# A change to a kernel

A Trainium2 kernel in raw Bass. Each change is traced through the code before it is run; then its result is given, and at the end why.

## The inputs

From the reference program:

~~~python
D_MODEL = 1024
BATCH = 1
SEQ = 512
DEPTH = 2
N_HEADS = 8
Q_LORA = 256
KV_LORA = 128
QK_NOPE = 64
QK_ROPE = 32
QK_DIM = QK_NOPE + QK_ROPE
V_DIM = 64
ATTN_WIDTH = N_HEADS * V_DIM
ROPE_THETA = 10000.0
Q_BLOCK = 128
D_SSM = 512
GROUP_CH = 16
N_GROUPS = D_SSM // GROUP_CH
STATE = 64
DT_MIN = 0.001
DT_MAX = 0.1
D_FF = ((8 * D_MODEL + 3 * 256 - 1) // (3 * 256)) * 256
IN_COLS = Q_LORA + KV_LORA + QK_ROPE + D_SSM + 2 * D_MODEL
EPS = 1e-6
kernel_name = "mla_s5_gated_hybrid_encoder"
_drawn_inputs = setup_inputs
def setup_inputs(seed: int = 0) -> dict:
    key = jax.random.key(seed)
    ks = jax.random.split(key, 32)
    def nrm(k, shape, fan_in):
        return jax.random.normal(k, shape, jnp.float32) * (fan_in ** -0.5)
    def gain(k, shape):
        return 1.0 + 0.02 * jax.random.normal(k, shape, jnp.float32)
    L = DEPTH
    n_idx = jnp.arange(STATE, dtype=jnp.float32)
    lam_re = -0.5 + 0.01 * jax.random.normal(ks[15], (L, 2, N_GROUPS, STATE), jnp.float32)
    lam_im = math.pi * n_idx + 0.01 * jax.random.normal(ks[16], (L, 2, N_GROUPS, STATE), jnp.float32)
    log_dt = jax.random.uniform(ks[17], (L, 2, N_GROUPS), jnp.float32,
                                minval=math.log(DT_MIN), maxval=math.log(DT_MAX))
    return {
        "x": jax.random.normal(ks[0], (BATCH, SEQ, D_MODEL), jnp.float32),
        "norm1_g": gain(ks[1], (L, D_MODEL)),
        "w_in": nrm(ks[2], (L, D_MODEL, IN_COLS), D_MODEL),
        "q_lat_g": gain(ks[3], (L, Q_LORA)),
        "w_uq": nrm(ks[4], (L, Q_LORA, N_HEADS * QK_DIM), Q_LORA),
        "kv_lat_g": gain(ks[5], (L, KV_LORA)),
        "w_uk": nrm(ks[6], (L, KV_LORA, N_HEADS * QK_NOPE), KV_LORA),
        "w_uv": nrm(ks[7], (L, KV_LORA, N_HEADS * V_DIM), KV_LORA),
        "q_norm_g": gain(ks[8], (L, QK_DIM)),
        "k_norm_g": gain(ks[9], (L, QK_DIM)),
        "w_attn_up": nrm(ks[10], (L, ATTN_WIDTH, D_MODEL), ATTN_WIDTH),
        "ssm_lam_re": lam_re,
        "ssm_lam_im": lam_im,
        "ssm_log_dt": log_dt,
        "ssm_b_re": nrm(ks[11], (L, 2, N_GROUPS, STATE, GROUP_CH), 2 * GROUP_CH),
        "ssm_b_im": nrm(ks[12], (L, 2, N_GROUPS, STATE, GROUP_CH), 2 * GROUP_CH),
        "ssm_c_re": nrm(ks[13], (L, 2, N_GROUPS, GROUP_CH, STATE), 2 * STATE),
        "ssm_c_im": nrm(ks[14], (L, 2, N_GROUPS, GROUP_CH, STATE), 2 * STATE),
        "ssm_d": jax.random.normal(ks[18], (L, D_SSM), jnp.float32),
        "w_glu": nrm(ks[19], (L, D_SSM, 2 * D_MODEL), D_SSM),
        "w_o": nrm(ks[20], (L, D_MODEL, D_MODEL), D_MODEL),
        "norm2_g": gain(ks[21], (L, D_MODEL)),
        "w_ffn_gate": nrm(ks[22], (L, D_MODEL, D_FF), D_MODEL),
        "w_ffn_up": nrm(ks[23], (L, D_MODEL, D_FF), D_MODEL),
        "w_ffn_down": nrm(ks[24], (L, D_FF, D_MODEL), D_FF),
    }
def setup_inputs(seed=0):
    import zlib
    import numpy as np
    out = dict(_drawn_inputs(seed))
    spreads = {}
    factors = {'norm1_g': 7.756,
     'q_lat_g': 8.0,
     'kv_lat_g': 8.0,
     'q_norm_g': 8.0,
     'k_norm_g': 8.0,
     'ssm_lam_re': 8.0,
     'ssm_b_re': 3.269,
     'ssm_b_im': 3.287,
     'ssm_c_re': 3.261,
     'ssm_c_im': 3.247,
     'norm2_g': 2.679}
    for name, (base, spread) in spreads.items():
        noise = np.random.default_rng([zlib.crc32(name.encode()), seed]).standard_normal(out[name].shape)
        drawn = base * np.exp(spread * noise) if base else spread * noise
        out[name] = jnp.asarray(drawn.astype(out[name].dtype))
    for name, factor in factors.items():
        out[name] = (out[name] * factor).astype(out[name].dtype)
    return out
~~~

## The kernel

This version passes the check below. Parts that the changes do not touch are left out, as marked.

~~~python
from contextlib import ExitStack
import numpy as np
import concourse.bass as bass
from concourse import mybir
ALU = mybir.AluOpType
ACT = mybir.ActivationFunctionType
AX = mybir.AxisListType
F32 = mybir.dt.float32
F32R = mybir.dt.float32r
P = 128
D_MODEL, SEQ, DEPTH = 1024, 512, 2
HEADS, QK, NOPE, ROPE, VD = 8, 96, 64, 32, 64
# ... lines 13 to 17 left out
KT = D_MODEL // P
TT = SEQ // P
# ... lines 20 to 22 left out
PAIRS = HEADS // 2
UNITS = 2 * TT
FB = D_FF // P
CHUNK = P // GCH
NCH = SEQ // CHUNK
BLOCKS = D_SSM // P
# ... lines 29 to 34 left out
S_U, S_LAT, S_GATE, S_ATT, S_UP, S_GLU, S_WO, S_FFN = 0, 4, 8, 24, 28, 32, 40, 48
# ... lines 36 to 40 left out
PREP_AT = tuple(9 + 5 * b for b in range(BLOCKS))
# ... lines 42 to 48 left out
C32 = BLOCKS * C8
PAR = 3 * C32 + 2 * C32 * GCH
# ... lines 51 to 53 left out
QKV = 2 * (QK + NOPE + VD)
QKC = 2 * (QK + NOPE)
# ... lines 56 to 58 left out
TRN = 2 * C8 * NCH
# ... lines 60 to 66 left out
def build(nc, xT, stream, gcols, gqk, grows, dskip, params, cmat, rope, ident_in, out):
    with ExitStack() as ctx:
# ... lines 69 to 140 left out
        rdec = sb("rdec", [P, DEPTH, C32])
# ... lines 142 to 144 left out
        for i in range(2):
# ... lines 146 to 149 left out
            U.append(r.take(f"U{i}", [P, BG, NCH]))
# ... lines 151 to 153 left out
        RV = r.take("RV", [P, 2, C8 * NCH])
        RT = r.take("RT", [P, 2, C8 * NCH])
        r.at += 1024
        S = r.take("S", [P, 2, C8, NCH])
        LZ = r.take("LZ", [P, TT, LAT])
        dec = r.take("dec", [P, C8, NCH])
        uT = [Region(main_at + 9216 + 4 * SEQ * i).take(f"uT{i}", [P, CHUNK, NCH]) for i in range(2)]
        Yt = SS
        ffn_top = XGB + 4 * SEQ * (2 * HB + 7)
        rot, pwc, pwi, BB, Call, Kf, work, CPp, par, small, pwr, TRa = ([] for _ in range(12))
        for l in range(DEPTH):
            ra = Region(ffn_top if l else KT * SEQ * 4)
            BB.append(ra.take(f"BB{l}", [P, 2, C32, 2 * GCH]))
            Call.append(ra.take(f"Call{l}", [P, BLOCKS, 2, C8 * GCH]))
            pwi.append(ra.take(f"pwi{l}", [P, 2, C32, CHUNK]))
# ... lines 169 to 176 left out
            rot.append(ra.take(f"rot{l}", [P, 3, C32]))
            pwc.append(ra.take(f"pwc{l}", [P, 2, C32, NPW]))
            if l == 0:
                work.append(Region(main_at).take(f"work{l}", [P, 2, C8 * NPW * GCH]))
                rb = Region(set_at[0])
                TRa.append(Region(set_at[0] + 4 * INT).take(f"TRa{l}", [P, 2, C32, NCH]))
            else:
                ra = Region(0)
                work.append(ra.take(f"work{l}", [P, 2, C8 * NPW * GCH]))
                TRa.append(Region(ra.at).take(f"TRa{l}", [P, 2, C32, NCH]))
# ... lines 187 to 190 left out
            small.append(rb.take(f"small{l}", [P, 26, C32]))
            if l == 0:
                assert rb.at <= set_at[0] + 4 * INT
                rb = Region(set_at[0] + 4 * INT + 8 * C32 * NCH)
            pwr.append(rb.take(f"pwr{l}", [P, 2, C32, NPW]))
        r = Region(0)
        qkv = [r.take(f"qkv{hp}", [P, TT, QKV]) for hp in range(PAIRS)]
# ... lines 198 to 213 left out
        qks = [Region(r.at + 4 * PAIRS * SEQ * i).take(f"qks{i}", [P, TT, QKC]) for i in range(2)]
# ... lines 215 to 218 left out
        yT = r.take("yT", [P, BLOCKS, CHUNK, NCH])
# ... lines 220 to 230 left out
        u_scr = nc.dram_tensor("u_scr", [BLOCKS, CHUNK, P, NCH], F32).ap()
        y_scr = nc.dram_tensor("y_scr", [BLOCKS, CHUNK, P, NCH], F32).ap()
# ... lines 233 to 247 left out
        slab_done = sem("slab_done")
# ... lines 249 to 266 left out
        gate_free = sem("gate_free")
# ... lines 268 to 283 left out
        y_copied = sem("y_copied")
# ... lines 285 to 287 left out
        qkv_copied = sem("qkv_copied")
        vh_ready = sem("vh_ready")
        v_ready = sem("v_ready")
        qk_sq = sem("qk_sq")
        qk_sqa = sem("qk_sqa")
        qk_ss = sem("qk_ss")
        qk_rms = sem("qk_rms")
        qk_inv = sem("qk_inv")
# ... lines 296 to 300 left out
        qkT_ready = sem("qkT_ready")
# ... lines 302 to 333 left out
        tr_ready = sem("tr_ready")
# ... lines 335 to 338 left out
        toep_loaded = [sem(f"toep_loaded{i}") for i in range(2)]
        v_taken = sem("v_taken")
        x_part = sem("x_part")
        xsq_ready = sem("xsq_ready")
        xl_ready = sem("xl_ready")
        glu_free = sem("glu_free")
        V_BANK = (4, 2)
        LAT_BANK = ((2, 3, 4), (4, 5, 2))
# ... lines 347 to 355 stand in the diff
            def raw(n):
                if n >= RAWS:
                    sp.wait_ge(slab_done, RING + n - RAWS + 1)
                sp.dma_start(raw_slab(n), stream[n]).then_inc(raw_loaded[n % RAWS], 16)
            def staged_slab(g):
                if g >= RAW + STAGES:
                    sp.wait_ge(wl_ready, g - STAGES + 1 - RAW)
                i = (g - RAW) % STAGES
# ... lines 364 to 380 left out
            def store_turns():
                sp.wait_ge(tr_ready, 1)
                for r in range(2):
                    at = CPN + r * C8 * NCH
                    sp.dma_start(ctd_scr[0, :, :, at:at + C8 * NCH].rearrange("b p q -> p b q"),
                                 TRa[0][:, r].rearrange("p (b c) k -> p b (c k)", b=BLOCKS)).then_inc(tr_stored, 16)
# ... lines 387 to 400 left out
            for k in range(KT):
# ... lines 402 to 406 left out
                if k == 5:
                    raw(1)
            raw(2)
# ... lines 410 to 412 left out
            for n in range(3, RAW - 2):
                raw(n)
            store_cp(0)
            raw(RAW - 2)
            staged_slab(RAW)
            staged_slab(RAW + 1)
            raw(RAW - 1)
# ... lines 420 to 448 left out
        def _(pool):
# ... lines 450 to 452 left out
            def remainder(n):
                s = n % RING
                pool.wait_ge(wh_ready, n + 1 - RAW)
                pool.wait_ge(slab_done, n + 1)
                pool.tensor_tensor(wl[:, s, :], stage[:, (n - RAW) % STAGES, :], wh[:, s, :].bitcast(F32),
                                   ALU.subtract).then_inc(wl_ready, 1)
            for l in range(0, DEPTH):
                if l == 0:
                    pool.wait_ge(wl_ready, S_ATT - RAW)
                for n in range(0 if l else S_ATT, S_UP):
# ... lines 463 to 469 stand in the diff
                                       ast[:, hp, 0, :].rearrange("p (t h) -> p t h", h=2)[:, :, :, None]
                                       .broadcast_to([P, TT, 2, QK]), ALU.mult)
                    pool.drain()
                q1, q2 = QW[:, :, :, NOPE:NOPE + HALF], QW[:, :, :, NOPE + HALF:QK]
                def rotated_products():
                    cs = [ctab[:, c, :, None, :].broadcast_to([P, TT, 2, HALF]) for c in range(4)]
                    for o, a, w in ((0, q1, cs[0]), (1, q2, cs[1]), (2, q2, cs[2]), (3, q1, cs[3])):
                        pool.tensor_tensor(rt[:, o], a, w, ALU.mult)
# ... lines 478 to 482 left out
                def v_rest(hp):
                    pool.wait_ge(vh_ready, PAIRS * l + hp + 1)
                    pool.tensor_tensor(vv[hp % 2][:, :, 1:3, :],
                                       qkv[hp][:, :, QKC:QKV].rearrange("p t (h q) -> p t h q", h=2),
                                       vv[hp % 2][:, :, 0::3, :].bitcast(F32), ALU.subtract).then_inc(v_ready, 1)
                def normed_keys(hp):
                    inv = ast[:, hp, 1, :].rearrange("p (t h) -> p t h", h=2)
                    pool.wait_ge(qkT_ps, 4 * (PAIRS * l + hp))
                    pool.tensor_tensor(KW_[:, :, :, 0:NOPE],
                                       qkv[hp][:, :, 2 * QK:QKC].rearrange("p t (h q) -> p t h q", h=2),
                                       inv[:, :, :, None].broadcast_to([P, TT, 2, NOPE]), ALU.mult)
                    pool.tensor_tensor(KW_[:, :, :, NOPE:QK], KR[:, :, None, :].broadcast_to([P, TT, 2, ROPE]),
                                       inv[:, :, :, None].broadcast_to([P, TT, 2, ROPE]), ALU.mult)
# ... lines 496 to 534 left out
        def _(act):
            def copy(o, i, **kw):
                return act.activation(o, i, ACT.Copy, **kw)
            def split(l, n):
# ... lines 539 to 541 left out
                act.wait_ge(slab_done, g + 1)
# ... lines 543 to 549 left out
            def gain_slab(n):
# ... lines 551 to 554 left out
                first, count = (2 * (n - S_LAT), 2) if S_LAT <= n < S_GATE else (0, KT)
                for i in range(count):
                    part = raw_slab(n)[:, i * w:(i + 1) * w]
                    last = copy(part, part, scale=gcol[:, first + i:first + i + 1])
# ... lines 559 to 573 left out
            def step_sizes(l):
                act.wait_ge(par_loaded, 16 * l + 16)
                act.activation(small[l][:, 0, :], par[l][:, 2 * C32:3 * C32], ACT.Exp).then_inc(dt_ready, 1)
# ... lines 577 to 597 left out
            def store_turns(l):
                act.wait_ge(tr_ready, l + 1)
                for r in range(2):
                    at = CPN + r * C8 * NCH
                    act.dma_start(ctd_scr[l, :, :, at:at + C8 * NCH].rearrange("b p q -> p b q"),
                                  TRa[l][:, r].rearrange("p (b c) k -> p b (c k)", b=BLOCKS)).then_inc(tr_stored, 16)
# ... lines 604 to 646 left out
            def output_y(l, b):
                act.wait_ge(y_done, BLOCKS * l + b + 1)
                if BLOCKS * l + b:
                    act.wait_ge(y_sent, 16 * (BLOCKS * l + b))
                copy(Yt[:].rearrange("p (q g k) -> p g q k", g=2, k=NCH),
                     ps[:, 6:8, 0:PG * NCH].rearrange("p g (q k) -> p g q k", k=NCH)).then_inc(y_copied, 1)
                if b + 2 < BLOCKS:
                    load_u(l, b + 2)
                    load_readout(l, b + 2)
                    load_taps(l, b + 2)
                act.wait_ge(y_copied, BLOCKS * l + b + 1)
                act.dma_start(y_scr[b].rearrange("s (c g) k -> (s c) (g k)", g=BG), Yt[:]).then_inc(y_sent, 16)
            def turned_latents(l, c):
                act.wait_ge(latT_ps, LC * l + c + 1)
                at = GCOLS * l + 2 * KT + c
                copy(latTh[:, c, :], ps[:, LAT_BANK[l][c], :], scale=gcol[:, at:at + 1]).then_inc(latTh_ready, 1)
            def prepare(l, at):
                if at == 0:
                    load_gains(l)
                    load_params(l)
                if at == 1:
                    step_sizes(l)
# ... lines 669 to 675 stand in the diff
                        input_map(l, b, 0, 2)
                    if at == first + 4:
                        input_map(l, b, 1, 2)
                        store_input_map(l, b)
                        store_cp(l, b)
                    if at == first + 5:
                        taps(l, b)
                    if at == first + 7:
                        store_taps(l, b)
            for l in range(0, DEPTH):
# ... lines 686 to 703 left out
                if l:
                    act.wait_ge(slab_done, RING + SLABS * l)
# ... lines 706 to 736 left out
                act.wait_ge(slab_done, RING + SLABS * l + S_LAT + 4)
# ... lines 738 to 752 left out
                def gate_out(g):
                    act.wait_ge(gate_free, 2 * KT * l + g + 3)
                    act.activation(gates[:, g, :], gates[:, g, :], ACT.Sigmoid).then_inc(gate_done, 1)
                if l == 0:
# ... lines 757 to 798 left out
                    output_y(0, 0)
                    gate_out(10)
                    gate_out(11)
                    output_y(0, 1)
# ... lines 803 to 808 left out
                    output_y(0, 2)
                    turned_latents(0, 0)
                    turned_latents(0, 1)
                    gate_out(14)
                    turned_latents(0, 2)
                    gate_out(15)
                    output_y(0, 3)
                else:
                    for g in range(2 * KT):
# ... lines 818 to 825 stand in the diff
                        if g == 8:
                            turned_latents(l, 2)
                            output_y(l, 3)
                        if g >= 2:
                            gate_out(g - 2)
                    gate_out(2 * KT - 2)
                    gate_out(2 * KT - 1)
                split(l, S_ATT + AHEAD)
                def raw(i):
                    act.wait_ge(qkv_ps, PAIRS * TT * l + i + 1)
                    copy(qkv[i // TT][:, i % TT, :], ps[:, qkv_bank(i), 0:QKV]).then_inc(qkv_copied, 1)
                def root(first, last):
                    act.wait_ge(qk_ss, PAIRS * l + last)
                    act.activation(ast[:, first:last], ast[:, first:last], ACT.Sqrt, bias=eps[:], scale=1.0 / QK).then_inc(qk_rms, 1)
                def v_high(hp):
# ... lines 841 to 846 left out
                    copy(vv[hp % 2][:, :, 0::3, :], qkv[hp][:, :, QKC:QKV].rearrange("p t (h q) -> p t h q", h=2))\
                        .then_inc(vh_ready, 1)
                def turned(hp, i):
                    n = PAIRS * l + hp
                    c, bank = (TURN if hp else TURN_FIRST)[i]
# ... lines 852 to 866 left out
                        act.wait_ge(o_added, 2 * n - 1 + h)
                    else:
                        act.wait_ge(q_ready, n + 2)
                        act.wait_ge(k_normed, n + 2)
                    copy(oth[h * VD:(h + 1) * VD, :], ps[(1 - h) * VD:(2 - h) * VD, 4 + h, :]).then_inc(o_other, 1)
                def output(hp):
                    n = PAIRS * l + hp
                    act.wait_ge(o_scaled, n + 1)
# ... lines 875 to 892 stand in the diff
                    if 2 <= a < STEPS + 2:
                        v = a - 2
                        act.wait_ge(pT_ps, at - 1)
                        if v >= 4 and v % 2 == 0:
                            act.wait_ge(pv_done, 4 * PAIRS * l + v // 2 - 1)
                        copy(pTh[:, v // 2 % 2, :, v % 2 * P:(v % 2 + 1) * P],
                             ps[:, 2 + v % 2, :].rearrange("p (t q) -> p t q", q=P)).then_inc(pTh_ready, 1)
                    if a < STEPS:
# ... lines 901 to 908 left out
                    if a == 4:
                        root(2, PAIRS)
# ... lines 911 to 942 left out
                for i in range(0, KT // 4):
                    for j in range(4):
                        m = 4 * i + j
                        split(l, S_GLU + AHEAD + m)
                        act.wait_ge(slab_done, RING + SLABS * l + S_GLU + 1 + m)
# ... lines 948 to 959 left out
                for h, (first, count) in enumerate(HALVES):
                    for k in range(count):
                        for j in range(2):
                            split(l, S_HALF[h] + AHEAD + 2 * k + j)
                        at = FB * l + first + k + 1
# ... lines 965 to 988 left out
        def _(dve):
            tt, ts, stt, cp = dve.tensor_tensor, dve.tensor_scalar, dve.scalar_tensor_tensor, dve.tensor_copy
            MUL, ADD, SUB = ALU.mult, ALU.add, ALU.subtract
            def complex_product(o, a, b, t):
                tt(o[0], a[0], b[0], MUL)
                tt(o[1], a[0], b[1], MUL)
                tt(t[0], a[1], b[1], MUL)
                tt(t[1], a[1], b[0], MUL)
                dve.drain()
                tt(o[0], o[0], t[0], SUB)
                return tt(o[1], o[1], t[1], ADD)
            for s, n in ((gate_free, 2), (up_free, 4), (glu_free, 2), (xm_ready, 4), (x2_ready, 2), (ffn_free, 2)):
                dve.sem_inc(s, n)
# ... lines 1002 to 1015 left out
            def angles(l):
                f = lambda i, n=1: field(l, i, n)
                lre, lim = par[l][:, 0:C32], par[l][:, C32:2 * C32]
# ... lines 1019 to 1038 left out
            def scales(l):
                f = lambda i, n=1: field(l, i, n)
                lre, lim = par[l][:, 0:C32], par[l][:, C32:2 * C32]
# ... lines 1042 to 1062 left out
            def powers(l):
                w_ = work[l]
# ... lines 1065 to 1068 left out
                for m in (1, 2, 4):
                    w = [pwr[l][:, r, :, m:m + 1].broadcast_to([P, C32, m]) for r in range(2)]
                    a = [pwr[l][:, r, :, 1:m + 1] for r in range(2)]
                    o = [pwr[l][:, r, :, m + 1:2 * m + 1] for r in range(2)]
                    t = [w_[:, r, 0:C32 * m].rearrange("p (c m) -> p c m", m=m) for r in range(2)]
                    complex_product(o, a, w, t)
                    dve.drain()
            def input_matrix(l):
                Bv = par[l][:, 3 * C32:PAR].rearrange("p (r c g) -> p r c g", r=2, c=C32)
                w = [field(l, 22 + 2 * r)[:, :, None].broadcast_to([P, C32, GCH]) for r in range(2)]
                t = [work[l][:, r, 0:C32 * GCH].rearrange("p (c g) -> p c g", g=GCH) for r in range(2)]
                complex_product([BB[l][:, 0, :, 0:GCH], BB[l][:, 1, :, 0:GCH]], [Bv[:, 0], Bv[:, 1]], w, t)
# ... lines 1081 to 1090 left out
            def input_powers(l, b, part):
# ... lines 1092 to 1095 left out
                t = [work[l][:, r, 0:C8 * P].rearrange("p (c s g) -> p c s g", s=CHUNK, g=GCH) for r in range(2)]
                a = [BB[l][:, r, cols, None, 0:GCH].broadcast_to(sh) for r in range(2)]
                w = [pwi[l][:, r, cols, :, None].broadcast_to(sh) for r in range(2)]
                if part == 0:
                    if b >= ahead:
                        dve.wait_ge(in_stored[(b - ahead) % 2], 16 * (2 * l + (b - ahead) // 2 + 1))
                    elif l and b == 0:
                        dve.wait_ge(tr_stored, 32 * l + 32)
                    tt(o[0], a[0], w[0], MUL)
                    tt(o[1], a[0], w[1], MUL)
                    tt(t[0], a[1], w[1], MUL)
                    tt(t[1], a[1], w[0], MUL)
                else:
# ... lines 1109 to 1114 stand in the diff
                    cp(TR[:, 0, :, 0], rot[l][:, 2, :])
                    cp(TR[:, 1, :, 0], rot[l][:, 1, :])
                    dve.drain()
                for m in ms:
                    w = [TR[:, r, :, m - 1:m].broadcast_to([P, C32, m]) for r in range(2)]
                    a = [TR[:, r, :, 0:m] for r in range(2)]
                    o = [TR[:, r, :, m:2 * m] for r in range(2)]
                    t = [work[l][:, r, 0:C32 * m].rearrange("p (c m) -> p c m", m=m) for r in range(2)]
                    last = complex_product(o, a, w, t)
                    if 2 * m == NCH:
                        last.then_inc(tr_ready, 1)
                    dve.drain()
            def output_powers(l, b, part):
# ... lines 1128 to 1131 left out
                w = [pwc[l][:, r, cols, :, None].broadcast_to(sh) for r in range(2)]
                a = [Call[l][:, b, r, :].rearrange("p (c g) -> p c g", g=GCH)[:, :, None, :].broadcast_to(sh)
                     for r in range(2)]
                t = [work[l][:, r, :].rearrange("p (c s g) -> p c s g", s=NPW, g=GCH) for r in range(2)]
# ... lines 1136 to 1140 left out
                else:
# ... lines 1142 to 1148 left out
                    tt(c0, c0, work[l][:, 0, :], SUB)
                    stt(c1, c1, -1.0, work[l][:, 1, :], MUL, SUB).then_inc(cp_ready, 1)
                dve.drain()
            def direct_taps(l, b):
# ... lines 1153 to 1155 left out
                tt(KD[:], identm[:, None, P:P + GCH].broadcast_to([P, 2, GCH]),
                   dsk[:, BLOCKS * l + b, :][:, :, None].broadcast_to([P, 2, GCH]), MUL)
# ... lines 1158 to 1163 left out
            def prepare(l, at):
                if at == 1:
                    angles(l)
                if at == 3:
                    scales(l)
                    powers(l)
                if at == 4:
                    input_matrix(l)
                if at == 5:
                    ordered_powers(l)
# ... lines 1174 to 1181 stand in the diff
                for b, first in enumerate(PREP_AT):
                    if at == first:
                        input_powers(l, b, 0)
                    if at == first + 1:
                        input_powers(l, b, 1)
                        output_powers(l, b, 0)
                    if at == first + 2:
                        output_powers(l, b, 1)
            for l in range(0, DEPTH):
# ... lines 1191 to 1208 left out
                for j in range(4):
                    dve.wait_ge(slab_done, RING + SLABS * l + S_U + j + 1)
# ... lines 1211 to 1225 left out
                def gate(g):
                    dve.wait_ge(slab_done, RING + SLABS * l + S_GATE + g + 1)
                    tt(gates[:, g, :], ps[:, gate_bank(l, g), :], RS[:], MUL).then_inc(gate_free, 1)
                def latents():
# ... lines 1230 to 1232 left out
                    tt(kr, kr, grow[:, 1:2, :].broadcast_to([P, TT, ROPE]), MUL)
# ... lines 1234 to 1244 left out
                    for o, trig, g in ((0, cos, 0), (1, sin, 1), (2, cos, 1), (3, sin, 0)):
                        tt(ctab[:, o, :, :], trig, grow[:, 0:1, g * HALF:(g + 1) * HALF].broadcast_to([P, TT, HALF]), MUL)
                    dve.drain().then_inc(latn_ready, 1)
                def states(b):
                    i = b % 2
                    TR = turns_of(CPTR[i])
                    done = BLOCKS * l + b
                    cp(dec[:], rdec[:, l, C8 * b:C8 * b + C8][:, :, None].broadcast_to([P, C8, NCH]))
# ... lines 1253 to 1256 left out
                    T0, T1 = (TR[:, r].rearrange("p c k -> p (c k)") for r in range(2))
# ... lines 1258 to 1276 left out
                    if b == 0:
# ... lines 1278 to 1280 left out
                        dve.memset(S[:, :, 1::2, NCH - 1], 0.0)
                    for r, op in ((0, SUB), (1, ADD)):
                        a, b_ = (w.rearrange("p (c k) -> p c k", k=NCH) for w in (RV[:, r, :], RT[:, 1 - r, :]))
                        tt(S[:, r, 0::2, 1:NCH], a[:, 0::2, 0:NCH - 1], b_[:, 0::2, 0:NCH - 1], op)
                        last = tt(S[:, r, 1::2, 0:NCH - 1], a[:, 1::2, NCH - 2::-1], b_[:, 1::2, NCH - 2::-1], op)
# ... lines 1286 to 1292 left out
                def remainder(n):
                    s = n % RING
                    dve.wait_ge(wh_ready, n + 1 - RAW)
                    dve.wait_ge(slab_done, n + 1)
                    tt(wl[:, s, :], stage[:, (n - RAW) % STAGES, :], wh[:, s, :].bitcast(F32), SUB).then_inc(wl_ready, 1)
                if l == 0:
# ... lines 1299 to 1301 left out
                    turns(0, (1, 2, 4, 8))
# ... lines 1303 to 1314 left out
                    turns(0, (16,))
# ... lines 1316 to 1322 left out
                    turns(0, (32,))
# ... lines 1324 to 1367 left out
                    turned_latents(0)
                    turned_latents(1)
                    gate(8)
                    turned_latents(2)
                    for g in range(9, 2 * KT):
                        gate(g)
                def squares(hp):
                    for t in range(TT):
# ... lines 1376 to 1387 stand in the diff
                                      AX.X, ADD)
                    dve.drain()
# ... lines 1390 to 1396 stand in the diff
                    inv = ast[:, hp, 1, :].rearrange("p (t h) -> p t h", h=2)
                    tt(KW_[:, :, :, 0:NOPE], qkv[hp][:, :, 2 * QK:QKC].rearrange("p t (h q) -> p t h q", h=2),
                       inv[:, :, :, None].broadcast_to([P, TT, 2, NOPE]), MUL)
                    tt(KW_[:, :, :, NOPE:QK], KR[:, :, None, :].broadcast_to([P, TT, 2, ROPE]),
                       inv[:, :, :, None].broadcast_to([P, TT, 2, ROPE]), MUL).then_inc(k_normed, 1)
                def turned(hp, i):
                    n = PAIRS * l + hp
                    c, bank = (TURN if hp else TURN_FIRST)[i]
                    dve.wait_ge(qkTh_ready, 4 * n + (i + 1))
                    stt(qkTl[hp % 2][:, c, :], ps[0:QK, bank, :], gcol2[:, c // 2:c // 2 + 1],
                        qkTh[hp % 2][:, c, :].bitcast(F32), MUL, SUB).then_inc(qkT_ready, 1)
# ... lines 1408 to 1412 left out
                    dve.wait_ge(o_other, 2 * n + h + 1)
                    tt(of[half, :], ps[half, 4 + h, :], oth[half, :], ADD).then_inc(o_added, 1)
                def scaled(hp):
                    dve.wait_ge(r_copied, PAIRS * l + hp + 1)
                    dve.drain()
                    tt(of[:], of[:], Rn[:], MUL).then_inc(o_scaled, 1)
                def output(hp):
                    dve.wait_ge(oh_ready, PAIRS * l + hp + 1)
# ... lines 1421 to 1432 stand in the diff
                    if a < STEPS:
                        e = a % DEEP
                        dve.wait_ge(score_ps, at + 1)
                        dve.reduce_max(nmx[:, e:e + 1], ps[:, a % 2, :], AX.X, negate=True).then_inc(max_ready, 1)
                    if a >= UNITS and u == 3:
# ... lines 1438 to 1445 stand in the diff
                        dve.wait_ge(exp_ready, at)
                        dve.reciprocal(prc[:, (hp - 1) % 2, :], psm[:, (hp - 1) % 2, :]).then_inc(prc_ready, 1)
                    if 2 <= a < STEPS + 2:
                        v = a - 2
                        o = (slice(None), v // 2 % 2, slice(None), slice(v % 2 * P, (v % 2 + 1) * P))
                        dve.wait_ge(pTh_ready, at - 1)
                        tt(pTl[o], ps[:, 2 + v % 2, :].rearrange("p (t q) -> p t q", q=P),
                           pTh[o].bitcast(F32), SUB).then_inc(pT_ready, 1)
# ... lines 1454 to 1463 left out
                for j in range(4):
                    dve.wait_ge(slab_done, RING + SLABS * l + S_UP + j + 1)
# ... lines 1466 to 1487 left out
                for i in range(0, KT // 4):
                    for j in range(4):
                        m = 4 * i + j
                        dve.wait_ge(slab_done, RING + SLABS * l + S_WO + 1 + m)
# ... lines 1492 to 1499 left out
                for h, (first, count) in enumerate(HALVES):
                    for k in range(count):
                        b = k % 2
                        at = FB * l + first + k + 1
                        dve.wait_ge(slab_done, RING + SLABS * l + S_HALF[h] + 2 * k + 1)
                        tt(act1[:, b, :], ps[:, 4 + 2 * b, :], RS[:], MUL).then_inc(gn_ready, 1)
                        dve.wait_ge(slab_done, RING + SLABS * l + S_HALF[h] + 2 * k + 2)
# ... lines 1507 to 1515 left out
                    for m in range(KT):
# ... lines 1517 to 1519 left out
                        else:
                            dve.wait_ge(slab_done, RING + SLABS * l + S_DOWN[h] + count * (m + 1) // 8)
# ... lines 1522 to 1530 left out
        def _(pe):
# ... lines 1532 to 1561 left out
            pe.sem_inc(slab_done, RING)
            def prepare(l, at):
                for b, first in enumerate(PREP_AT):
                    if at == first + 3:
# ... lines 1566 to 1568 left out
                    if at == first + 4:
                        input_map(l, b, 1, 2)
                    if at == first + 5:
                        pe.wait_ge(inT_ready, 2 * (BLOCKS * l + b) + 2)
                        taps(l, b)
            for l in range(0, DEPTH):
# ... lines 1575 to 1583 left out
                for j in range(4):
# ... lines 1585 to 1598 left out
                    last.then_inc(slab_done, 1)
# ... lines 1600 to 1610 left out
                for j in range(4):
# ... lines 1612 to 1623 left out
                    last.then_inc(slab_done, 1)
                pe.wait_ge(u_taken, 4 * l + 4)
                def gate(g):
                    ready(S_GATE + g)
                    if l and g in (2, 3):
                        pe.wait_ge(lat_rms, l + 1)
                    elif l and g in (4, 5):
                        pe.wait_ge(gate_free, 2 * KT * l + g - 1)
                    else:
                        pe.wait_ge(gate_free, 2 * KT * l + g + 1)
                    for k in range(KT):
                        last = projected(ps[:, gate_bank(l, g), :], S_GATE + g, k, k == 0, k == KT - 1)
                    last.then_inc(slab_done, 1)
                def inputs(b):
# ... lines 1638 to 1641 left out
                    for q in range(PG):
                        for d in range(2):
                            c = 2 * q + d
                            for r in range(2):
                                for gi in range(2):
                                    rhs = U[i][:, 2 * q + gi, ::-1] if d else U[i][:, 2 * q + gi, :]
                                    last = pe.matmul(ps[gi * STATE:(gi + 1) * STATE, V_BANK[l] + r, c * NCH:(c + 1) * NCH],
# ... lines 1649 to 1651 left out
                def outputs(b):
# ... lines 1653 to 1656 left out
                    if b:
                        pe.wait_ge(y_copied, BLOCKS * l + b)
                    for gi in range(2):
                        for q in range(PG):
                            pe.matmul(ps[:, 6 + gi, q * NCH:(q + 1) * NCH], Toep[i][:, 2 * q + gi, :], U[i][:, 2 * q + gi, :],
                                      start=(q == 0), stop=False, skip_group_check=True)
                    pe.wait_ge(s_ready, BLOCKS * l + b + 1)
                    for q in range(PG):
                        for d in range(2):
                            at = (1 - d) * GCH
                            for r in range(2):
                                for gi in range(2):
                                    h = slice(gi * STATE, (gi + 1) * STATE)
                                    last = pe.matmul(ps[:, 6 + gi, q * NCH:(q + 1) * NCH], CP[h, r, 2 * q + d, at:at + P],
# ... lines 1671 to 1722 left out
                    gate(15)
                    turned_latents(2)
                    outputs(3)
                else:
                    inputs(0)
                    gate(0)
                    inputs(1)
                    gate(1)
                    gate(2)
# ... lines 1732 to 1739 stand in the diff
                    gate(6)
                    outputs(2)
                    gate(7)
                    turned_latents(0)
                    turned_latents(1)
                    gate(8)
                    turned_latents(2)
# ... lines 1747 to 1763 stand in the diff
                    wp = [w[:, (SLABS * l + S_ATT + hp) % RING, :] for w in (wh, wl)]
                    tok = slice(t * P, (t + 1) * P)
                    o = ps[:, qkv_bank(i), :]
                    for c in range(QC):
                        products(o[:, 0:2 * QK], (latTh[:, c, tok], latTl[:, c, tok]),
                                 [w[:, c * 2 * QK:(c + 1) * 2 * QK] for w in wp], c == 0, c == QC - 1)
                    last = products(o[:, 2 * QK:QKV], (latTh[:, QC, tok], latTl[:, QC, tok]),
                                    [w[:, 4 * QK:4 * QK + 2 * P] for w in wp], True, True)
                    last.then_inc(qkv_ps, 1)
                def turn(hp, i):
                    n = PAIRS * l + hp
                    c, bank = (TURN if hp else TURN_FIRST)[i]
                    if i == 0:
                        pe.wait_ge(q_ready, n + 1)
                    if i == 1:
                        pe.wait_ge(k_normed, n + 1)
                    if i >= 2 and hp:
                        pe.wait_ge(qkT_ready, 4 * n + i - 1)
                    for t in range(TT):
# ... lines 1783 to 1797 stand in the diff
                    return products(ps[:, 2 * j + c, :], weight(l, S_UP + j, k * 2 * P + c * P, P),
                                    (oTh[:, k, :], oTl[:, k, :]), k == 0, k == PAIRS - 1)
                for a in range(STEPS + 4):
                    hp, u = a // UNITS, a % UNITS
                    n = PAIRS * l + hp
                    at = STEPS * l + a
                    if a < STEPS:
                        h, tok = u // TT, slice((u % TT) * P, (u % TT + 1) * P)
                        if u % TT == 0:
                            pe.wait_ge(qkT_ready, 4 * n + 2 * (h + 1))
                        if a >= 2:
                            pe.wait_ge(exp_ready, at - 1)
# ... lines 1810 to 1815 stand in the diff
                            turn(hp + 1, u - 3)
                    if 2 <= a < STEPS + 2:
                        v = a - 2
                        pe.wait_ge(exp_ready, at - 1)
                        if v >= 2:
                            pe.wait_ge(pT_ready, at - 3)
                        for t in range(TT):
                            last = pe.transpose(ps[:, 2 + v % 2, t * P:(t + 1) * P],
                                                prob[v % DEEP][:, t * P:(t + 1) * P], ident)
                        last.then_inc(pT_ps, 1)
                    if a > UNITS and u == 1:
                        pe.wait_ge(prc_ready, n)
                        pe.wait_ge(qkT_ready, 4 * n)
                        for h in range(2):
                            for t in range(TT):
                                c = h * TT + t
                                last = pe.matmul(ps[h * VD:(h + 1) * VD, 6, t * P:(t + 1) * P],
                                                 prc[:, (hp - 1) % 2, c:c + 1].broadcast_to([P, VD]), ident,
# ... lines 1834 to 1861 left out
                for j in range(2):
                    for c in range(2):
                        last = up_product(j, c, PAIRS - 1)
                    last.then_inc(slab_done, 1)
                for j in range(2, 4):
# ... lines 1867 to 1871 left out
                    last.then_inc(slab_done, 1)
                for i in range(0, KT // 4):
                    for j in range(4):
# ... lines 1875 to 1882 left out
                        last.then_inc(slab_done, 1)
# ... lines 1884 to 1893 left out
                for j in range(2):
                    out_product(j, KT - 1).then_inc(slab_done, 1)
                for j in range(2, KT):
# ... lines 1897 to 1900 left out
                    last.then_inc(slab_done, 1)
                for h, (first, count) in enumerate(HALVES):
                    for b in range(count):
                        for j in range(2):
                            n = S_HALF[h] + 2 * b + j
                            ready(n)
                            pe.wait_ge(ffn_free, FB * l + first + b + 1)
# ... lines 1908 to 1912 left out
                            last.then_inc(slab_done, 1)
# ... lines 1914 to 1917 left out
                    for m in range(KT):
# ... lines 1919 to 1926 left out
                        for k in range(count):
# ... lines 1928 to 1930 left out
                            if m == 0:
                                pe.wait_ge(hidl_ready, FB * l + first + k + 1)
                            last = products(ps[:, m % 2, :], weight(l, S_DOWN[h] + q // 8, q % 8 * P, P),
                                            (hidh[:, k, :], hidl[:, k, :]), k == 0, k == count - 1)
                            if q % 8 == 7:
                                last.then_inc(slab_done, 1)
# ... lines 1937 to 1940 left out
def lay_out(x, norm1_g, w_in, q_lat_g, w_uq, kv_lat_g, w_uk, w_uv, q_norm_g, k_norm_g,
# ... lines 1942 to 1948 left out
    def put(at, n, parts, col=0):
# ... lines 1950 to 1965 left out
    for h, (first, count) in enumerate(HALVES):
        put(S_HALF[h], 2 * count, gate_up[:, first:first + count])
        part = down[:, :, first:first + count].reshape(L, count, 8, P, P).transpose(0, 1, 3, 2, 4)
# ... lines 1969 to 1974 left out
    grows = np.broadcast_to(rows[:, :, NOPE:].reshape(L, 1, 2 * ROPE), (L, P, 2 * ROPE))
    gqk = np.concatenate([rows[:, :, :NOPE], np.ones((L, 2, ROPE), np.float32)], -1).transpose(0, 2, 1)
    dskip = ssm_d.reshape(L, BLOCKS, PG, 1, 2, GCH).transpose(2, 3, 5, 0, 1, 4)
    dskip = np.broadcast_to(dskip, (PG, 2) + dskip.shape[2:]).reshape(P, -1)
# ... lines 1979 to 1982 left out
    dt = np.broadcast_to(ssm_log_dt[..., None], ssm_log_dt.shape + (STATE,))
# ... lines 1984 to 2008 left out
~~~

## The check

Each version is built for the chip and then run in the instruction-level simulator with its race detector on. The run must end, and the outputs must be finite and agree with the reference within bounds. A version can fail by a data race, a semaphore race, a deadlock, NaN or inf, wrong values, a read of memory that it has not written, or a refusal by the build. The simulator fills memory that was never written with NaN and refuses most reads of bytes that still belong to an earlier tile. The race detector takes semaphore waits and drains, with what follows from them, as order. Queue order serves between TensorE's matmuls and transposes, except in the row-tile case below; on another engine it does not order a compute instruction's write after an earlier compute instruction's read, whatever the distance. It also counts as data races, when nothing orders them, two engines on one PSUM bank and 32-partition quadrant, reads included; two matmuls from different row tiles of one tiling mode into one bank and quadrant; and two Pool instructions in which different Q7 cores both read or both write the same 16 partitions, the cores being counted from each operand's start partition. A wait on an engine's compute instruction covers its earlier compute instructions. Most reads of SBUF or PSUM bytes last written under another tensor's name are refused, padding included.

## Change 1, to the kernel above

~~~diff
--- before.py
+++ after.py
@@ -347,9 +347,9 @@
         def gate_bank(l, g):
             return 4 + g % 2 if l and g in (2, 3) else g % 2
         TURN = ((0, 7), (2, 6), (1, 7), (3, 6))
-        TURN_FIRST = ((0, 4), (2, 5), (1, 6), (3, 7))
+        TURN_FIRST = ((0, 0), (2, 1), (1, 2), (3, 3))
         def qkv_bank(i):
-            return (4 + i) % 8
+            return 4 + i % TT if i // TT != 1 else i % TT
         block = ctx.enter_context(nc.Block())
         @block.sync
         def _(sp):
@@ -463,7 +463,7 @@
                     remainder(SLABS * l + n)
                 def normed(hp):
                     n = PAIRS * l + hp
-                    pool.wait_ge(qk_inv, 2 * l + (1 if hp < 2 else 2))
+                    pool.wait_ge(qk_inv, 3 * l + min(hp, 2) + 1)
                     if hp:
                         pool.wait_ge(qkT_ps, 4 * n)
                     pool.tensor_tensor(QW[:], qkv[hp][:, :, 0:2 * QK].rearrange("p t (h q) -> p t h q", h=2),
@@ -669,7 +669,7 @@
                 if at == 2:
                     trigs(l)
                     scaled_gain(l)
-                if at == PREP_AT[0] - 1:
+                if at == PREP_AT[0]:
                     store_turns(l)
                 for b, first in enumerate(PREP_AT):
                     if at == first + 3:
@@ -818,8 +818,8 @@
                         split(l, S_GATE + AHEAD + g)
                         if g in (0, 2):
                             load_map(l, 2 + g // 2)
-                        if g in (2, 3, 6):
-                            output_y(l, (2, 3, 6).index(g))
+                        if g in (2, 4, 6):
+                            output_y(l, g // 2 - 1)
                         if g == 7:
                             turned_latents(l, 0)
                             turned_latents(l, 1)
@@ -875,18 +875,21 @@
                     copy(oTh[:, hp, :], of[:]).then_inc(oh_ready, 1)
                 def squared(i):
                     hp, t = i // TT, i % TT
-                    if hp == 3:
-                        act.wait_ge(qk_ss, PAIRS * l + 2)
                     act.activation(qks[1][:, t, :], ps[:, qkv_bank(i), 0:QKC], ACT.Square).then_inc(qk_sqa, 1)
-                for i in range(PAIRS * TT):
+                for i in range(3 * TT):
                     raw(i)
-                    if i // TT % 2:
+                    if i // TT == 1:
                         squared(i)
-                    if i == 8:
-                        root(0, 2)
+                    if i == 5:
+                        root(0, 1)
+                    if i == 9:
+                        root(1, 2)
+                    if i == 10:
                         v_high(0)
                 for i in range(4):
                     turned(0, i)
+                for i in range(3 * TT, PAIRS * TT):
+                    raw(i)
                 for a in range(STEPS + 2):
                     hp, u = a // UNITS, a % UNITS
                     at = STEPS * l + a
@@ -1109,6 +1112,16 @@
                     tt(o[0], o[0], t[0], SUB)
                     tt(o[1], o[1], t[1], ADD).then_inc(bpi_ready, 1)
                 dve.drain()
+            def last_turns(l, lo, hi):
+                TR, m = TRa[l], NCH // 2
+                w = [TR[:, r, :, m - 1:m].broadcast_to([P, C32, hi - lo]) for r in range(2)]
+                a = [TR[:, r, :, lo:hi] for r in range(2)]
+                o = [TR[:, r, :, m + lo:m + hi] for r in range(2)]
+                t = [work[l][:, r, 0:C32 * (hi - lo)].rearrange("p (c m) -> p c m", m=hi - lo) for r in range(2)]
+                last = complex_product(o, a, w, t)
+                if hi == m:
+                    last.then_inc(tr_ready, 1)
+                dve.drain()
             def turns(l, ms):
                 TR = TRa[l]
                 if ms[0] == 1:
@@ -1174,8 +1187,8 @@
                     turns(l, (1, 2, 4))
                 if at == 6:
                     turns(l, (8, 16))
-                if at == 7:
-                    turns(l, (32,))
+                if at in (7, 8):
+                    last_turns(l, 16 * (at - 7), 16 * (at - 6))
                 for b, first in enumerate(PREP_AT):
                     if at == first + 6:
                         direct_taps(l, b)
@@ -1376,12 +1389,12 @@
                         i = hp * TT + t
                         o = ps[:, qkv_bank(i), 0:QKC]
                         dve.wait_ge(qkv_copied, PAIRS * TT * l + i + 1)
-                        tt(qks[0][:, t, :], o, qkv[hp][:, t, 0:QKC], MUL).then_inc(qk_sq, 1)
+                        tt(qks[hp % 2][:, t, :], o, qkv[hp][:, t, 0:QKC], MUL).then_inc(qk_sq, 1)
                     dve.drain()
                 def sums(hp):
                     q = qks[hp % 2]
-                    if hp % 2:
-                        dve.wait_ge(qk_sqa, 8 * l + 4 * (hp // 2 + 1))
+                    if hp == 1:
+                        dve.wait_ge(qk_sqa, TT * l + TT)
                     dve.tensor_reduce(ast[:, hp, 0, :], q[:, :, 0:2 * QK].rearrange("p t (h q) -> p t h q", h=2),
                                       AX.X, ADD)
                     dve.tensor_reduce(ast[:, hp, 1, :], q[:, :, 2 * QK:QKC].rearrange("p t (h q) -> p t h q", h=2),
@@ -1390,7 +1403,7 @@
                     k2 = ast[:, hp, 1, :].rearrange("p (t h) -> p t h", h=2)
                     tt(k2, k2, kss[:, :, None].broadcast_to([P, TT, 2]), ADD).then_inc(qk_ss, 1)
                 def inverse(first, last):
-                    dve.wait_ge(qk_rms, 2 * l + (2 if first else 1))
+                    dve.wait_ge(qk_rms, 3 * l + first + 1)
                     dve.reciprocal(ast[:, first:last], ast[:, first:last]).then_inc(qk_inv, 1)
                     dve.drain()
                 def normed_keys(hp):
@@ -1421,12 +1434,14 @@
                     tt(oTl[:, hp, :], of[:], oTh[:, hp, :].bitcast(F32), SUB).then_inc(o_ready, 1)
                 squares(0)
                 sums(0)
-                sums(1)
-                inverse(0, 2)
+                inverse(0, 1)
                 normed_keys(0)
                 squares(2)
+                sums(1)
+                inverse(1, 2)
                 for i in range(4):
                     turned(0, i)
+                squares(3)
                 for a in range(STEPS + 2):
                     hp, u = a // UNITS, a % UNITS
                     at = STEPS * l + a
@@ -1438,8 +1453,8 @@
                         added(hp - 1, 0)
                     if a < STEPS and hp + 1 < PAIRS and u >= 4:
                         turned(hp + 1, u - 4)
-                    if a in (1, 2):
-                        sums(a + 1)
+                    if a in (1, 3):
+                        sums(2 + a // 2)
                     if a == 5:
                         inverse(2, PAIRS)
                     if a and u == 0:
@@ -1732,8 +1747,8 @@
                     pe.wait_ge(lat_rms, l + 1)
                     outputs(0)
                     gate(3)
+                    gate(4)
                     outputs(1)
-                    gate(4)
                     inputs(2)
                     gate(5)
                     inputs(3)
@@ -1747,17 +1762,17 @@
                     outputs(3)
                     for g in range(9, 2 * KT):
                         gate(g)
-                pe.wait_ge(gate_free, 2 * KT * l + 2 * KT + 2)
-                pe.wait_ge(y_copied, BLOCKS * l + BLOCKS)
                 pe.wait_ge(latT_ready, LC * l + LC)
                 def qkv_tile(hp, t):
                     i = hp * TT + t
                     if t == 0:
                         pe.wait_ge(wl_ready, SLABS * l + S_ATT + hp + 1 - RAW)
-                    if hp == 2:
-                        pe.wait_ge(qk_sq, 8 * l + t + 1)
-                    if hp == 3:
-                        pe.wait_ge(qk_sqa, 8 * l + t + 1)
+                    if i == 2:
+                        pe.wait_ge(y_copied, BLOCKS * l + BLOCKS)
+                    if i == 4:
+                        pe.wait_ge(gate_free, 2 * KT * l + 2 * KT + 2)
+                    if hp >= 2:
+                        pe.wait_ge(qk_sq, 3 * TT * l + TT * (hp - 2) + t + 1)
                     if i >= 4 and t == 3:
                         pe.wait_ge(qkv_copied, PAIRS * TT * l + i - 3)
                         pe.sem_inc(slab_done, 1)
@@ -1783,15 +1798,14 @@
                         last = pe.transpose(ps[0:QK, bank, t * P:(t + 1) * P], (QW, KW_)[c // 2][:, t, c % 2, :],
                                             ident)
                     last.then_inc(qkT_ps, 1)
-                for hp in range(PAIRS):
+                for hp in range(3):
                     for t in range(TT):
                         qkv_tile(hp, t)
-                pe.wait_ge(qkv_copied, PAIRS * TT * (l + 1))
-                pe.sem_inc(slab_done, 1)
-                pe.wait_ge(qk_sq, 8 * (l + 1))
+                pe.wait_ge(qk_sqa, TT * (l + 1))
                 for i in range(4):
                     turn(0, i)
-                pe.wait_ge(qk_sqa, 8 * (l + 1))
+                for t in range(TT):
+                    qkv_tile(3, t)
                 def up_product(j, c, k):
                     if j == 0:
                         pe.wait_ge(o_ready, PAIRS * l + k + 1)
@@ -1810,6 +1824,11 @@
                         qh, ql = qkTh[hp % 2], qkTl[hp % 2]
                         products(ps[:, a % 2, :], (qh[:, h, tok], ql[:, h, tok]),
                                  (qh[:, 2 + h, :], ql[:, 2 + h, :]), True, True).then_inc(score_ps, 1)
+                        if a == 2:
+                            pe.wait_ge(qkT_ready, 4 * n + 4)
+                            pe.wait_ge(qkv_copied, PAIRS * TT * (l + 1))
+                            pe.wait_ge(qk_sq, 3 * TT * (l + 1))
+                            pe.sem_inc(slab_done, 1)
                         if hp + 1 < PAIRS and 3 <= u < 7:
                             if u == 4 and hp:
                                 pe.wait_ge(r_copied, n)
~~~

### Trace

1. The diff, hunk by hunk.
 - `TURN_FIRST` moves the first turns to PSUM banks 0..3. `qkv_bank` gives i=0..3 banks 4..7, i=4..7 banks 0..3, and i=8..11 and i=12..15 banks 4..7.
 - Pool `normed`: the `qk_inv` target becomes 3l+min(hp,2)+1.
 - ACT `prepare`: `store_turns` is called one step later.
 - ACT layer 1: `output_y` is called at g 2, 4, 6.
 - ACT qkv loop: 12 raws, squares only for hp 1, roots at i=5 and i=9, `v_high(0)` at 10, then the turns, then raws 12..15.
 - DVE: `last_turns` is new and replaces `turns(l, (32,))`.
 - DVE `squares` picks `qks[hp % 2]`. `sums` waits on `qk_sqa` only for hp 1. `inverse` waits on `qk_rms` 3l+first+1. The order of the calls changes.
 - DVE step loop: `sums(2)` at a=1 and `sums(3)` at a=3.
 - PE: gate(4) precedes outputs(1). The waits in `qkv_tile` are new. Pair 3 follows the turns. The last `slab_done` increment moves to a==2.

2. Banks of the first tiles, layer 0. Tile 0 goes to bank 4, formerly behind waits on `gate_free` and `y_copied`. Gates in layer 0 use g%2, banks 0 and 1. Bank 4 was used by `V_BANK[0]` and `LAT_BANK[0][2]`. The wait `latT_ready >= LC*l+LC` precedes every tile, and `outputs` waits on `s_ready`. Tiles 2 and 3 need banks 6 and 7, where ACT `output_y` reads; `if i == 2` waits for `y_copied` 4. Tile 4 needs bank 0, and `if i == 4` waits for `gate_free` 18. These writes are ordered.

3. Does ACT overwrite gate inputs too early with `qkv[0]`? `raw(0)` waits for `qkv_ps`, which a PE matmul raises after all gate matmuls. The PSUM page of the Trainium skill states that matmuls start and complete in program order, so those reads are over. ACT's own `gate_out(15)` waited for `gate_free` 18 already. This closes.

4. Tile 8 returns to bank 4. `if hp >= 2` asks for `qk_sq >= 0+0+0+1`, which DVE `squares(0)` at t=0 raises after waiting for `qkv_copied` 1. Both readers of bank 4 are finished. Tile 11 asks for `qk_sq` 4 and `qkv_copied` 8; its reader `squares(0)` at t=3 is in place. Tile 4 has the `gate_free` wait and no `qk_sq` wait, and needs none because bank 0 held no qkv tile.

5. ACT, layer 0, run by hand. raw(0)..raw(3) bring `qkv_copied` to 4. raw(4) and squared(4) follow, then raw(5) and squared(5), then `root(0, 1)`, which waits for `qk_ss >= 1`. DVE runs `squares(0)`, needing `qkv_copied` 1..4, and then `sums(0)`, giving `qk_ss`=1. The root passes and raises `qk_rms` to 1. DVE `inverse(0, 1)` waits for 0+0+1=1 and passes. `normed_keys(0)` then issues its two products.

6. ACT continues: raw(6), squared(6), raw(7), squared(7), raw(8), raw(9). `qkv_copied` is now 10 and `qk_sqa` is 4. At i==9 comes `root(1, 2)`. Its first line is `act.wait_ge(qk_ss, PAIRS * l + last)`, so the target is 0+2=2. Question: who supplies the second `qk_ss` increment? Only `sums` ends with `.then_inc(qk_ss, 1)`, one per call. The increment must come from DVE's second call of `sums`.

7. DVE order after `normed_keys(0)`: `squares(2)`, then `sums(1)`. `squares(2)` runs t=0..3 with i=8, 9, 10, 11 and waits `qkv_copied >= i + 1`:
 - t=0 needs 9, available.
 - t=1 needs 10, available.
 - t=2 needs 11, which only raw(10) supplies.
 - raw(10) stands after `root(1, 2)` on the ACT queue.
 So ACT waits for `qk_ss` 2, held behind `squares(2)` on DVE, while DVE waits for `qkv_copied` 11, held behind the root on ACT.

8. Could anything break this loop? The start-up `dve.sem_inc` list names `gate_free`, `up_free`, `glu_free`, `xm_ready`, `x2_ready` and `ffn_free`, and `qk_ss` is not among them. A hidden head start would also have released the old `root(0, 2)` before its sums; no printed line gives one. `qkv_copied` is raised only in `raw`. The old order had `sums(1)` ahead of `squares(2)`, with `root(0, 2)` at i==8 needing exactly that second sum, so the count of one increment per sum agrees with the passing code. Pool cannot supply either semaphore: `normed(0)` only waits on `qk_inv`. PE may complete tiles 10 and 11, since `qk_sq` 4 and `qkv_copied` 8 are met, and then stops in turn(0,1..) or at pair 3, raising neither semaphore. The queues are in order for ACT and DVE, as the TensorE page's queue paragraph states, so no later `raw(10)` slips past.

9. Remaining places, briefly. In layer 0 `qks[0]` is rewritten by `squares(2)` after `sums(0)` on the same DVE queue, with drains at the ends of `inverse` and `squares` in between. `qk_sq` has 12 increments a layer (pairs 0, 2, 3), matching 3*TT. `qk_rms` and `qk_inv` have three each, matching 3l. `last_turns` for lo=0,hi=16 writes columns 32..47, and lo=16,hi=32 writes 48..63; both read column 31 and raise `tr_ready` once. It belongs to `prepare`, whereas layer 0 prints `turns(0, (32,))` directly. The layer-1 exchanges of `output_y` and gate(4) lie beyond the point of step 7. Nothing here fails sooner.

10. Weighing. The cyclic wait in steps 6 and 7 holds for every timing, in layer 0, before the first attention step. The changed bank writes that precede it are ordered by `latT_ready`, `y_copied`, `gate_free` and `qk_sq`. The forecast is that the run stops with ACT in `root(1, 2)` and DVE in `squares(2)` at t=2.

Verdict before the run: it deadlocks (chance of passing: 3 in 100).

### Result

The version deadlocked.

~~~text
DeadlockException: Deadlock detected!
simulate(): machine quiescent with 38 timeline(s) still parked — deadlock:
  core 0 I-1873: parked on SemWait { wait: SyncWait { sync_type: semaphore, id: 172, ant_name: Some("qk_ss"), wait_mode: sem_ge_imm, wait_value: Some(2), wait_reg: None }, receive_overhead_ns: 8 }
  core 0 I-261: parked on SemWait { wait: SyncWait { sync_type: semaphore, id: 125, ant_name: Some("wl_ready"), wait_mode: sem_ge_imm, wait_value: Some(11), wait_reg: None }, receive_overhead_ns: 0 }
  core 0 I-4199: parked on SemWait { wait: SyncWait { sync_type: semaphore, id: 167, ant_name: Some("qkv_copied"), wait_mode: sem_ge_imm, wait_value: Some(11), wait_reg: None }, receive_overhead_ns: 7 }
[cut]
~~~

## Trying a fix

Step 7 found this: I-1873 is ACT's `root(1, 2)`, parked on `qk_ss` 2, and I-4199 is `squares(2)`, parked on `qkv_copied` 11; the message is cut thereafter. `sums(1)` must precede `squares(2)`; that keeps the early root and needs only tiles 4..7.

~~~diff
--- before.py
+++ after.py
@@ -1437,7 +1437,7 @@
                 inverse(0, 1)
                 normed_keys(0)
-                squares(2)
                 sums(1)
                 inverse(1, 2)
+                squares(2)
                 for i in range(4):
                     turned(0, i)
~~~

`sums(1)` needs `qk_sqa` 4, raised by `squared(7)` before the root; `inverse(1, 2)` needs `qk_rms` 2, then raw(10) and raw(11) free `squares(2)`. Semaphore counts stay, and the drain in `sums(1)` still separates its reads from `squares(3)`. Tiles 8 and 9 need only `squares(0)`. The remaining risk is a later fault hidden until now: the delayed `store_turns`, the layer-1 gate order, or `slab_done` at a==2 against left-out splits. Chance of passing: 80 in 100.

The patched version passed the check.

The run confirms that this order passes; it was not run on a chip. The patch cures the cycle and gives up `squares(2)` ahead of the second root. "`sums(1)` must precede `squares(2)`" is stricter than needed: with the root at `i == 9` it is enough that `sums(1)` precedes the third tile of `squares(2)`, and with the root behind `raw(11)` this cycle would not arise in either order. "Tiles 8 and 9 need only `squares(0)`" is false: tile 8 also waits for `wl_ready` under `if t == 0:`.

## Why change 1 failed

The deciding rule is that a wait on an in-order queue also holds whatever stands behind it, including the increment that its partner needs. It comes from the code's waits and increments, with the TensorE page's statement that ACT and DVE queues are strict FIFO. Before the change `sums(1)` stood ahead of `squares(2)`, so the root's second sum needed no later copy. By that rule a chip would hang too (not run).

The trace in hindsight. The forecast was right, and steps 6 and 7 decided it.

Step 9 is wrong in "with drains at the ends of `inverse` and `squares` in between". The drain ending `squares(0)` comes before `sums(0)`, and the one ending `squares(2)` comes after its writes. Of those two, only the drain in `inverse` lies between; the drain inside `sums(0)`, after its reductions, lies there as well.

Step 8's "then stops in turn(0,1..) or at pair 3" is a guess resting partly on left-out Pool lines. The printed `k_normed` 1 is supplied by `normed_keys(0)`. In pair 3 the `qk_sq` targets start at 5; DVE had reached 6, so tile 14, asking 7, is unmet.

The deadlock settles the doubt about a hidden `qk_ss` head start. The pass of the patched version shows that, in its order, no later fault which the check catches follows the point of the cycle.

To carry over. When a change reorders work on an in-order engine or moves a wait, recount for each blocking wait how far the partner's queue can get, including every wait standing ahead of the call that supplies the increment.
